# A change to a kernel

A Trainium2 kernel in raw Bass. Each change is traced through the code before it is run; then its result is given, and at the end why.

## The inputs

From the reference program:

~~~python
D_MODEL = 1024
BATCH = 1
SEQ = 512
DEPTH = 1
HEAD_DIM = 64
NSA_HEADS = 8
NSA_KV_GROUPS = 2
NSA_REP = NSA_HEADS // NSA_KV_GROUPS
SB_HEADS = 8
CMP_BLOCK = 32
CMP_STRIDE = 16
CMP_HIDDEN = 2 * HEAD_DIM
SEL_BLOCK = 64
SEL_TOPK = 8
WINDOW = 512
Q_BLOCK = 128
SEL_Q_CHUNK = 64
D_FF = -(-8 * D_MODEL // (3 * 256)) * 256
RMS_EPS = 1e-6
NEG_INF = -1e30
FORCE_PRIORITY = 1e4
ATTN_SCALE = 1.0 / math.sqrt(HEAD_DIM)
NSA_Q_DIM = NSA_HEADS * HEAD_DIM
NSA_KV_DIM = 6 * NSA_KV_GROUPS * HEAD_DIM
NSA_GATE_DIM = 3 * NSA_HEADS
SB_QKV_DIM = 3 * SB_HEADS * HEAD_DIM
MERGE_DIM = 2 * D_MODEL
D_IN = NSA_Q_DIM + NSA_KV_DIM + NSA_GATE_DIM + SB_QKV_DIM + MERGE_DIM
IN_SPLITS = (NSA_Q_DIM, NSA_Q_DIM + NSA_KV_DIM, NSA_Q_DIM + NSA_KV_DIM + NSA_GATE_DIM,
             NSA_Q_DIM + NSA_KV_DIM + NSA_GATE_DIM + SB_QKV_DIM)
PLE_DIM = 256
EPS = 1e-6
GM_WIDTH = 512
GM_GROUPS = 8
GM_CHUNK = 128
HG_HEADS = 4
HG_KEY = 128
HG_VAL = 128
HG_CHUNK = 64
HG_KW = HG_HEADS * HG_KEY
def setup_inputs(seed=0):
    out = dict(first_inputs(seed))
    for name, value in second_inputs(seed + 1).items():
        if name != "x":
            out[name + "_2"] = value
    return out
def setup_inputs(seed=0):
    import zlib
    import numpy as np
    out = dict(_drawn_inputs(seed))
    spreads = {}
    factors = {'cmp_pos_k': 53.061,
     'cmp_pos_v': 7.907,
     'gm_ln_g_2': 23.106,
     'gm_ln_b_2': 41.564,
     'hg_lb_param_2': 21.746,
     'g_ple_2': 6.163}
    for name, (base, spread) in spreads.items():
        noise = np.random.default_rng([zlib.crc32(name.encode()), seed]).standard_normal(out[name].shape)
        drawn = base * np.exp(spread * noise) if base else spread * noise
        out[name] = __import__('jax').numpy.asarray(drawn.astype(out[name].dtype))
    for name, factor in factors.items():
        out[name] = (out[name] * factor).astype(out[name].dtype)
    return out
~~~

## The kernel

This version passes the check below. Parts that the changes do not touch are left out, as marked.

~~~python
from contextlib import ExitStack, contextmanager
import numpy as np
import concourse.bass as bass
from concourse import mybir
ALU = mybir.AluOpType
ACT = mybir.ActivationFunctionType
AX = mybir.AxisListType
F32 = mybir.dt.float32
F32R = mybir.dt.float32r
I32 = mybir.dt.int32
U32 = mybir.dt.uint32
P = 128
D = 1024
KD = D // P
T = 512
NT = T // P
CH = 512
# ... lines 18 to 23 left out
NCMP = (T - CMP_BLOCK) // CMP_STRIDE + 1
# ... lines 25 to 28 left out
EXPERTS, EGROUPS = 32, 4
# ... lines 30 to 32 left out
CAP = 64
SPILL = 16
PAIRS = EXPERTS // 2
SLOTS = (PAIRS + SPILL) * P
NOBODY = 4 * T
# ... lines 38 to 51 left out
        self.after = []
# ... lines 53 to 69 left out
class Build:
# ... lines 71 to 73 left out
        self.block = None
# ... lines 75 to 94 left out
    def sb(self, name, shape, dt=F32):
        return self.ctx.enter_context(self.nc.sbuf_tensor(name, shape, dt))
    def open_work(self):
        self.work = ExitStack()
        self.ctx.callback(self.close_work)
        self.w1flat, self.u_big, self.scr = (
            self.work.enter_context(self.nc.sbuf_tensor(f"{n}_{self.reopened}", [P, k * U], F32, side="right"))
            for n, k in (("w1flat", 8), ("u_big", 13), ("scr", 4)))
        self.reopened += 1
    def open_tail(self):
# ... lines 105 to 107 left out
        def take(name, units, dt=F32):
            return self.work.enter_context(self.nc.sbuf_tensor(f"{name}_tail", [P, units * U], dt, side="right"))
# ... lines 110 to 124 left out
    def parts(self, name, shape):
        return self.area.enter_context(self.nc.sbuf_tensor(name, shape, F32R, side="right"))
    def begin_program(self):
        if self.block is None:
            self.open_program = ExitStack()
            self.block = self.open_program.enter_context(self.nc.Block())
    def end_program(self):
        self.open_program.close()
        self.block = None
    def sem(self, name):
        s = self.nc.alloc_semaphore(name=name)
        self.passing.append(s)
        return s
# ... lines 138 to 169 left out
    a, add = b.a, b.ch.add
# ... lines 171 to 209 left out
        b.c_merge2.append((gates, add(feature_tiles(a[up][0], 0, D), region=next(regions))))
# ... lines 211 to 223 left out
def stage_constants(b):
# ... lines 225 to 230 left out
    b.g1row = b.sb("g1row", [P, D])
    b.g2row = b.sb("g2row", [P, D])
    b.x_back = b.sem("x_back")
def stage_modulation(b):
# ... lines 235 to 240 left out
    loads, x_in, pool_done, cols, cols_out, silu, added, squared, var, root, inv, y_done, turned, raw, summed, mod, mul, ev_a, ev_d = (
        b.sem(f"op_{n}") for n in ("loads", "x", "pool", "cols", "vcol", "silu", "added", "squared", "var", "root", "inv",
                                   "rows", "turn", "raw", "summed", "mod", "mul", "eva", "evd"))
    landed = [b.sem(f"op_piece{k}") for k in range(KD)]
    def piece(k):
        return b.ring[:, k // 2, k % 2 * 2 * D:(k % 2 + 1) * 2 * D]
    with ExitStack() as ps_ctx:
        psv, psc = (ps_ctx.enter_context(nc.psum_tensor(f"op_{n}", [P, CH], F32)) for n in ("v", "c"))
        ps = [ps_ctx.enter_context(nc.psum_tensor(f"op_ps{i}", [P, CH], F32)) for i in range(4)]
        block = ps_ctx.enter_context(nc.Block())
        @block.sync
        def _(sp):
            sp.dma_start(b.x[:], a["x"][0].rearrange("(t p) d -> p t d", p=P)).then_inc(x_in, 16)
# ... lines 254 to 324 left out
        def _(act):
            act.wait_ge(cols_out, 1)
            nc.scalar.activation(b.sc[:], b.vcol[:, VAT_ROWS + KD:VAT_ROWS + 2 * KD], ACT.Silu).then_inc(silu, 1)
            act.wait_ge(x_in, 16)
# ... lines 329 to 344 left out
def stage_norm(b, name, mul, add, made=None, rows_out=None,
               residual_row=None, save=None):
    if made is not None or name in ("n2", "n3", "n4", "n5"):
# ... lines 348 to 350 left out
    sq_a, sq_d, var, root, inv, y_a, y_d, turned, ev_a, ev_d, passd = (
        b.sem(f"{name}_{n}") for n in ("sqa", "sqd", "var", "root", "inv", "ya", "yd", "turn", "eva", "evd", "pass"))
    row, row_in = b.scr[:, 0:D], b.sem(f"{name}_rowin")
    passes = 2 if residual_row is not None else 1
    if rows_out is not None:
        b.open_tail()
        b.rows_saved, b.wr_in = b.sem("rows_saved"), b.sem("wr_in")
        b.wr = b.scr[:, U:2 * U].rearrange("p (k n) -> p k n", k=KD)
        b.wr_clear = b.sem("wr_clear")
# ... lines 360 to 362 left out
    with ExitStack() as ps_ctx:
        ps = [ps_ctx.enter_context(nc.psum_tensor(f"{name}_ps{i}", [P, CH], F32)) for i in range(KD)]
        block = ps_ctx.enter_context(nc.Block())
# ... lines 366 to 440 left out
        mm = nc.tensor.matmul(ps, w[:, k, n0:n0 + P], hT[:, k, :], start=(k == 0), stop=(k == kt - 1))
# ... lines 442 to 444 left out
        mm = nc.tensor.matmul(ps, hT[:, k, t * P:t * P + P], w[:, k, :],
                              start=start and k == 0, stop=stop and k == kt - 1)
# ... lines 447 to 453 left out
class Parts:
    def __init__(self, b, name, units, release=True, wait=None, made=None):
# ... lines 456 to 460 left out
        else:
            self.h = [b.parts(f"{name}_h{i}", [P, KD, T]) for i in range(2)]
            self.w = [[b.parts(f"{name}_w{i}{j}", [P, D]) for j in range(2)] for i in range(2)]
        self.h_hi, self.h_lo, self.hi, self.lo, self.used = (
            b.sem(f"{name}_{n}") for n in ("h_hi", "h_lo", "w_hi", "w_lo", "w_used"))
# ... lines 466 to 514 left out
class Steps:
    def __init__(self, b, name, src, chunks, slot_of, slots, gate_row=None):
        self.b, self.nc, self.src, self.gate_row, self.slot_of, self.slots = b, b.nc, src, gate_row, slot_of, slots
        self.steps = [(k, c, k - k0, k == k1 - 1) for k0, k1, c in chunks for k in range(k0, k1)]
        self.s_hi, self.w_hi, self.lo, self.used, self.scaled = (
            b.sem(f"{name}_{n}") for n in ("s_hi", "w_hi", "lo", "used", "scaled"))
# ... lines 521 to 566 left out
def stage_project1(b):
    nc, a = b.nc, b.a
    b.begin_program()
    b.cmp_in = b.sem("cmp_in")
    b.qT = b.s_a[:, 0:4 * T].rearrange("p (n t) -> p n t", n=4)
    b.sqT = b.s_a[:, 4 * T:8 * T].rearrange("p (n t) -> p n t", n=4)
    b.skT = b.s_a[:, 8 * T:12 * T].rearrange("p (n t) -> p n t", n=4)
    b.sv = b.s_a[:, 12 * T:16 * T].rearrange("p (t n) -> p t n", t=NT)
    b.kk = [b.s_b[:, i * 2 * T:(i + 1) * 2 * T].rearrange("p (g t) -> p g t", g=2) for i in range(2)]
    b.kvc = [b.reg_a[:, (4 + 2 * i) * T:(6 + 2 * i) * T].rearrange("p (g t) -> p g t", g=2) for i in range(2)]
    b.vv = [b.s_b[:, (6 + i) * T:(7 + i) * T].rearrange("p (t n) -> p t n", t=NT) for i in range(2)]
# ... lines 578 to 584 left out
    tiles += [(4, n * P, "T", b.skT[:, n, :]) for n in range(4)]
# ... lines 586 to 590 left out
    direct, ev_a, ev_d, cleared, bias_in, added = (b.sem(f"p1_{n}") for n in ("direct", "eva", "evd", "cleared", "bias", "added"))
    units, unit_of = [], []
    for i, (c, n0, kind, _) in enumerate(tiles):
# ... lines 594 to 597 left out
        elif kind in ("q", "T", "dup"):
# ... lines 599 to 601 left out
    b.early.enter_context(b.parts_area())
# ... lines 603 to 605 left out
    with ExitStack() as ps_ctx:
        ps = [ps_ctx.enter_context(nc.psum_tensor(f"p1_ps{i}", [P, CH], F32)) for i in range(NB)]
        block = b.block
# ... lines 609 to 627 left out
        def _(pe):
            for i, (c, n0, kind, _) in enumerate(tiles):
# ... lines 630 to 632 left out
                if kind in ("q", "T", "dup"):
# ... lines 634 to 658 left out
        def move(eng, copy, scaled, i, done):
# ... lines 660 to 667 left out
            elif kind in ("T", "wide"):
# ... lines 669 to 716 left out
def stage_compress(b):
    nc, a = b.nc, b.a
    mod_sums, mod_flat, mod_cols, mod_rows, moved_cols, moved_rows = (
        b.sem(f"cmp_{n}") for n in ("msums", "mflat", "mcols", "mrows", "mcolout", "mrowout"))
    b.cmp_moved_d, b.cmp_moved_a = b.sem("cmp_oad"), b.sem("cmp_oaa")
# ... lines 722 to 736 left out
    pool, sel, win, hsum, hact, kcp, kco, dchain, sc, scm, expd, shared, pt, pte, o, gsig, vz, kept = (
        b.sem(f"cmp_{n}") for n in ("pool", "sel", "win", "hsum", "hact", "kcp", "kco", "chain", "sc", "scm",
                                    "exp", "shared", "pt", "pte", "o", "gsig", "vz", "kept"))
    slopes = [2.0 ** -(h + 1) for h in range(HEADS)]
    with ExitStack() as ps_ctx:
        def bank(n):
            return ps_ctx.enter_context(nc.psum_tensor(f"cmp_{n}", [P, CH], F32))
        ps_k, ps_h, ps_t, ps_s = bank("k"), bank("h"), [bank("t0"), bank("t1")], [bank("s0"), bank("s1")]
        ps_pos, ps_o, F = ps_t[0], [ps_k, ps_h, *ps_s], [bank("f0"), bank("f1")]
        block = b.block
# ... lines 747 to 760 left out
        row_banks = [ps_k, ps_h, ps_t[1], ps_s[1]]
        @block.tensor
        def _(pe):
# ... lines 764 to 818 left out
            for t in range(NT):
                for g in range(2):
                    at = (t % 2 * 2 + g) * P
                    mm = nc.tensor.transpose(ps_t[t // 2][:, at:at + P], cs[:, t, g * REP:(g + 1) * REP, :].rearrange("p h n -> p (h n)"), b.ident[:])
# ... lines 823 to 831 left out
        def _(dve):
# ... lines 833 to 895 left out
            for i in range(2):
                dve.wait_ge(pt, i + 1)
                nc.vector.tensor_copy(pTc[:, 2 * i:2 * i + 2], ps_t[i][:].rearrange("p (t g q) -> p t g q", t=2, g=2)).then_inc(pte, 1)
# ... lines 899 to 945 left out
def stage_attention(b):
    nc = b.nc
    b.bias = b.u_big[:, 0:HEADS * T].rearrange("p (h k) -> p h k", h=HEADS)
# ... lines 949 to 967 left out
    zero = b.small[:, 41:42]
    dist = wide[1]
    (scored, taken, z_taken, p_soft, masked, chain, p_stick, pt_ready, copied_a, copied_d, pv, o_moved, fac_made, widened,
     spread, shared, y_made, seen, biased) = (b.sem(f"at_{n}") for n in (
# ... lines 972 to 992 left out
    with ExitStack() as ps_ctx:
        def banks(n, k):
            return ps_ctx.enter_context(nc.psum_tensor(f"at_{n}", [P, k, CH], F32))
        ps_s = [banks(f"s{i}", 2) for i in range(2)]
        ps_t = banks("t", 2)
        ps_o = [banks(f"o{i}", 1) for i in range(2)]
        block = b.block
# ... lines 1000 to 1004 left out
        def _(pe):
# ... lines 1006 to 1020 left out
            def turn(g):
# ... lines 1022 to 1028 left out
                for e in range(2):
                    for c in range(units[i][0] + 1):
                        mm = nc.tensor.transpose(ps_t[:, e, c * P:c * P + P], buf(i)[:, e, c * P:c * P + P], b.ident[:])
# ... lines 1032 to 1045 left out
            for s in range(STEPS):
# ... lines 1047 to 1059 left out
                if r is not None:
                    pe.wait_ge(widened, 2 * r + 2)
                    wait_copied(pe, min(s - LAG, N - 1))
                    for kind in range(2):
                        for n in range(4):
                            mm = nc.tensor.matmul(ps_t[:, kind, n * P:n * P + P], wide[kind][:, n * P:n * P + P], b.ident[:],
# ... lines 1066 to 1068 left out
        def _(dve):
# ... lines 1070 to 1074 left out
            def weights(i):
# ... lines 1076 to 1083 left out
                for e in range(2):
                    last = nc.vector.tensor_tensor_scan(out=left[:, e, 0:k][:, ::-1], data0=w[:, e, 0:k][:, ::-1],
                                                        data1=zero.to_broadcast([P, k]), initial=1.0, op0=ALU.mult, op1=ALU.add)
                link(last)
                nc.vector.tensor_tensor(w[:, :, 0:k], left[:, :, 1:k + 1], left[:, :, 0:k], ALU.subtract).then_inc(p_stick, 1)
            link(nc.vector.memset(zero, 0.0))
            for s in range(STEPS):
                i = front(s)
                if i is not None and not stick(i):
# ... lines 1093 to 1100 left out
                    for e in range(2):
                        dve.wait_ge(scored, 2 * i + e + 1)
                        nc.vector.tensor_tensor_reduce(out=buf(i)[:, e, 0:k], in0=ps_s[i % 2][:, e, 0:k],
                                                       in1=b.bias[:, 2 * n + e, T - k:T], scale=-1.0, scalar=3e38, op0=ALU.add,
                                                       op1=ALU.min, accum_out=negm[:, m % 2, e:e + 1]).then_inc(taken, 1)
                r = block_end(s, LAG + 3)
                if r is not None:
# ... lines 1108 to 1111 left out
                    link(nc.vector.tensor_tensor(raw, raw, ps_t[:].rearrange("p b (n q) -> p b n q", n=4), ALU.mult))
# ... lines 1113 to 1119 left out
                if g is not None and stick(back[g]):
# ... lines 1121 to 1124 left out
                    nc.vector.tensor_copy(turned[g % 2][:, :, 0:k], ps_t[:, :, 0:k]).then_inc(copied_d, 1)
# ... lines 1126 to 1138 left out
        def _(act):
            for s in range(STEPS):
# ... lines 1141 to 1156 left out
                if g is not None and not stick(back[g]):
# ... lines 1158 to 1161 left out
                    nc.scalar.copy(turned[g % 2][:, :, 0:k], ps_t[:, :, 0:k]).then_inc(copied_a, 1)
# ... lines 1163 to 1173 left out
        def _(pool):
            pool.wait_ge(b.cmp_used, b.cmp_end)
            nc.gpsimd.iota(dist, pattern=[[1, T]], base=-(T - P), channel_multiplier=-1,
                           allow_small_or_imprecise_dtypes=True).then_inc(seen, 1)
            pool.wait_ge(seen, 1)
            nc.gpsimd.affine_select(out=dist, in_=dist, compare_op=ALU.is_ge, fill=MASKED, base=T - P,
                                    pattern=[[-1, T]], channel_multiplier=1).then_inc(seen, 1)
# ... lines 1181 to 1200 left out
def stage_merge(b, name, chunks, yaT, ybT, mT, x_load=None, h_wait=None):
# ... lines 1202 to 1206 left out
    h_back2 = b.sem("h_back2")
    proj, ready, sig, first, prod, ev = (b.sem(f"{name}_{n}") for n in ("proj", "ready", "sig", "first", "prod", "ev"))
# ... lines 1209 to 1211 left out
    with b.parts_area(), ExitStack() as ps_ctx:
        parts = Parts(b, name, units)
        ps_p, ps_g = ([ps_ctx.enter_context(nc.psum_tensor(f"{name}_{k}{i}", [P, CH], F32)) for i in range(2)] for k in "pg")
        block = b.block
# ... lines 1216 to 1305 left out
def stage_rows_out(b, name, srcT, chunks, gate_row=None):
    nc, a = b.nc, b.a
    kind = {"out1": "mod", "down": "twice", "out2": "rows"}[name]
    if kind == "mod":
        b.close_work()
        b.arena_open = ExitStack()
        b.arena = b.arena_open.enter_context(nc.sbuf_tensor("arena", [P, 26 * U], F32R, side="right"))
# ... lines 1313 to 1335 left out
        mul, add = b.mulcol[:, KD:2 * KD], b.modcol[:, 2 * KD:3 * KD]
# ... lines 1337 to 1339 left out
    ready, added, eps_in, row_in, gained, sq, sqz, root, inv, made, turned, hi, lo, made32, unit_hi, ev_d, late = (
        b.sem(f"{name}_{n}") for n in ("ready", "added", "eps", "row", "gained", "sq", "sqz", "root", "inv", "made", "turned",
                                       "h_hi", "h_lo", "made32", "unit", "evd", "late"))
    if kind == "rows":
        b.rows_saved, b.wr_in = [b.lasting_sem(f"rows_saved{i}") for i in range(3)], b.lasting_sem("wr_in")
        b.wr = b.g1row[:, U:2 * U].rearrange("p (k n) -> p k n", k=KD)
        b.wr_clear = b.sem("wr_clear")
    with ExitStack() as ps_ctx:
        ps = [ps_ctx.enter_context(nc.psum_tensor(f"{name}_ps{i}", [P, CH], F32)) for i in range(8)]
        block = b.block
# ... lines 1350 to 1392 left out
        def _(pool):
            if kind == "rows":
                pool.wait_ge(b.mx_stated, T // HG_CHUNK - 1)
# ... lines 1396 to 1561 left out
    b.end_program()
# ... lines 1563 to 1565 left out
def stage_ffn_up(b):
    nc = b.nc
    b.begin_program()
    guT = b.s_ab[:, 0:KF * T].rearrange("p (k t) -> p k t", k=KF)
    silu, ev = (b.sem(f"up_{n}") for n in ("silu", "ev"))
# ... lines 1571 to 1573 left out
    with ExitStack() as ps_ctx:
        parts = Parts(b, "up", units, made=arena_parts(b))
        ps = [[ps_ctx.enter_context(nc.psum_tensor(f"up_ps{i}{j}", [P, CH], F32)) for j in range(2)] for i in range(4)]
        block = b.block
# ... lines 1578 to 1613 left out
def stage_project2(b):
    nc = b.nc
    b.begin_program()
# ... lines 1617 to 1622 left out
    ev = b.sem("p2_ev")
# ... lines 1624 to 1629 left out
    b.gm_in, b.mixed_in = b.sem("gm_in"), [b.mixed_out[:, i * 2 * U:(i + 1) * 2 * U] for i in (2, 3)]
    z = [b.s_ab[:, (8 + 2 * t) * U:(10 + 2 * t) * U] for t in range(NT)]
    x_made = b.sem("p2_x")
    with ExitStack() as ps_ctx:
        ps = [ps_ctx.enter_context(nc.psum_tensor(f"p2_ps{i}", [P, CH], F32)) for i in range(8)]
        block = b.block
# ... lines 1636 to 1676 left out
def mixed_merge(b):
    nc = b.nc
    NCH, DG = T // HG_CHUNK, CH // GM_GROUPS
# ... lines 1680 to 1703 left out
    (tri, zeroed, chain, centred, squared, var, root, w_turned, wmask, normed, spatial, gated, a_turned, a_moved,
     lbs, e_done, kd, ln, scanned, kde, ebs, ends, k_ready, k_turned, k_moved, att, masked, grown, stated, o_done, o_sq, o_var,
     o_root, o_normed, b_turned, b_moved, moved, proj, used_up, sig, prod, merged) = (
        b.sem(f"mx_{n}") for n in (
# ... lines 1708 to 1712 left out
    with ExitStack() as ps_ctx:
        F = [ps_ctx.enter_context(nc.psum_tensor(f"mx_f{i}", [P, CH], F32)) for i in range(2)]
        H = [ps_ctx.enter_context(nc.psum_tensor(f"mx_h{i}", [P, CH], F32)) for i in range(6)]
        block = b.block
# ... lines 1717 to 2062 left out
def save_product(b, sp, i):
    sp.wait_ge(b.ple_out, i + 1)
    sp.dma_start(b.pw_dram[:, i * CH:(i + 1) * CH], b.pw_stage[i]).then_inc(b.pw_saved, 16)
def stage_router(b):
# ... lines 2067 to 2077 left out
    short, keep, listed = Area(b.u_big), Area(b.g1row), Area(b.g2row)
# ... lines 2079 to 2081 left out
    b.tokf = b.sb("tokf", [P, SLOTS // P])
    b.tok_first = b.sb("tok_first", [P, 1], U32)
    b.key = b.sb("tok_key", [P, 2 * NT])
    b.share = b.sb("share", [P, SLOTS // P])
    b.spill = b.sb("spill", [P, SPILL + 1], I32)
    b.tok_dram = nc.dram_tensor("tok_list", (SLOTS, 2), F32).ap()
    b.pw_dram = nc.dram_tensor("pw_saved", (P, 8 * U), F32).ap()
    b.ple_w = b.w1flat[:, 0:4 * U].rearrange("p (k n) -> p k n", k=2)
    prow = b.w1flat[:, 4 * U:6 * U].rearrange("p (t n) -> p t n", t=NT)
    b.pT = b.w1flat[:, 6 * U:8 * U].rearrange("p (k t) -> p k t", k=2)
    stage = nc.alloc_sbuf_tensor_at("pw_stage", [P, 4 * U], F32, offset=b.y_at)
    b.pw_stage = ([stage[:, i * U:(i + 1) * U] for i in range(4)] + [b.u_big[:, i * U:(i + 1) * U] for i in (6, 7)]
                  + [b.scr[:, i * U:(i + 1) * U] for i in (1, 2)])
    NE = EGROUPS + EXPERTS
    lgT, lg, tg, ohg = short.take(T), short.take(NT, NE), short.take(NT, EGROUPS), short.take(NT, EGROUPS)
    eg, sel, both, tt = short.take(NT, EGROUPS), short.take(NT, EXPERTS), short.take(NT + 1, EXPERTS), short.take(2 * NT, EXPERTS)
    (mg, pg, m1, m2, e2, r2, s1), at_rank = (short.take(NT) for _ in range(7)), short.take(2 * NT)
    before, join, zeros, io64 = short.take(P), short.take(NE), short.take(2 * P), short.take(CAP)
    by_rank = short.take(2 * NT, CAP)
    values = short.take(2 * NT * 2 * 2 * PAIRS).rearrange("p (i j v s) -> p i j v s", i=2 * NT, j=2, v=2)
    b.io32, b.io16, b.A = keep.take(EXPERTS), keep.take(SPILL), keep.take(EXPERTS)
    b.oh, b.rank = keep.take(2 * NT, EXPERTS), keep.take(NT + 1, EXPERTS)
    b.toks, b.entry = listed.take(2 * P), listed.take(2 * NT, 2)
    b.over, b.spf, b.slotf = listed.take(NT, EXPERTS), listed.take(SPILL), listed.take(2 * NT)
    b.X, b.Xi, b.B = (listed.take(EXPERTS) for _ in range(3))
    b.picks = listed.take(2 * NT, EXPERTS)
# ... lines 2108 to 2121 stand in the diff
            sp.dma_start(b.ple_w, feature_tiles(a["w_ple_2"][0], 0, D)).then_inc(p_in, 16)
            sp.wait_ge(b.rows_saved[0], 32)
            sp.wait_ge(b.rows_saved[1], 16)
            sp.wait_ge(b.rows_saved[2], 16)
            load_expert(b, sp, 6)
            sp.wait_ge(pool, 10)
            sp.dma_start(b.tok_dram.rearrange("(b s) o -> b (s o)", s=P), zeros[0:SLOTS // P, :]).then_inc(zero, 16)
            sp.wait_ge(logits, 1)
# ... lines 2130 to 2136 stand in the diff
                nc.gpsimd.iota(out, pattern=pattern, base=base, channel_multiplier=cm,
                               allow_small_or_imprecise_dtypes=True).then_inc(pool, 1)
            iota(io32, [[1, EXPERTS]])
            for k in range(2):
                iota(b.entry[:, k * NT:(k + 1) * NT, 0], [[P, NT]], cm=1)
                iota(b.key[:, k * NT:(k + 1) * NT], [[P, NT]], cm=1, base=-NOBODY)
            nc.gpsimd.memset(before, 1.0).then_inc(pool, 1)
            g.wait_ge(pool, 6)
            nc.gpsimd.affine_select(out=before, in_=before, compare_op=ALU.is_gt, fill=0.0, base=0,
                                    pattern=[[1, P]], channel_multiplier=-1).then_inc(pool, 1)
            iota(io64, [[1, CAP]])
            nc.gpsimd.memset(both[:, NT, :], 0.0).then_inc(pool, 1)
            nc.gpsimd.memset(zeros, 0.0).then_inc(pool, 1)
            iota(b.A, [[CAP, EXPERTS]])
            iota(b.io16, [[1, SPILL]])
        @block.tensor
        def _(pe):
            pe.wait_ge(b.wr_in, 32)
            for k in range(KD):
# ... lines 2156 to 2171 stand in the diff
            pe.wait_ge(pool, 10)
            pe.wait_ge(masks, 1)
            nc.tensor.matmul(ps_r[:, 0:(NT + 1) * EXPERTS], before, both.rearrange("p t e -> p (t e)"),
                             start=True, stop=False, skip_group_check=True)
            for d in range(1, NT + 1):
                mm = nc.tensor.matmul(ps_r[:, d * EXPERTS:(NT + 1) * EXPERTS], b.ones[:],
                                      both[:, 0:NT + 1 - d, :].rearrange("p t e -> p (t e)"),
                                      start=False, stop=(d == NT), skip_group_check=True)
            mm.then_inc(ranks, 1)
            early_product(nc, b, pe, ps_p[2], 2).then_inc(b.ple_done, 1)
            pe.wait_ge(placed, 3)
            for i in range(2 * NT):
                for j in range(2):
                    mm = nc.tensor.matmul(ps_t[64 * j:64 * j + 64, 0:2 * PAIRS], by_rank[:, i, :],
                                          values[:, i, j].rearrange("p v s -> p (v s)"), start=(i == 0), stop=(i == 2 * NT - 1))
            mm.then_inc(lists, 1)
            early_product(nc, b, pe, ps_p[3], 3).then_inc(b.ple_done, 1)
        @block.scalar
        def _(act):
            for k in range(2):
                act.wait_ge(p_turned, k + 1)
                nc.scalar.copy(b.pT[:, k, :], ps_p[k][:]).then_inc(p_moved, 1)
            act.wait_ge(expin, 1)
            nc.scalar.activation(eg, eg, ACT.Exp).then_inc(expd, 1)
            act.wait_ge(expin, 2)
            nc.scalar.activation(e2, e2, ACT.Exp).then_inc(expd, 1)
            for i in range(4):
                act.wait_ge(b.ple_done, i + 1)
                keep_product(nc, b, ps_p[i], i).then_inc(b.ple_out, 1)
        @block.vector
        def _(dve):
# ... lines 2203 to 2216 left out
            nc.vector.tensor_tensor(join, b.ident[:, 0:NE], b.ident[:, 64:64 + NE], ALU.add).then_inc(joined, 1)
            dve.wait_ge(logits, 1)
            nc.vector.tensor_copy(lgT, ps_l[:]).then_inc(lg_out, 1)
            dve.wait_ge(pool, 10)
            dve.wait_ge(turned_in, 1)
            link(nc.vector.tensor_copy(lg, ps_lt[:, 0:NT * NE].rearrange("p (t n) -> p t n", t=NT)))
            gl, el = lg[:, :, 0:EGROUPS], lg[:, :, EGROUPS:NE]
# ... lines 2224 to 2230 left out
            first_max(sel, EXPERTS, m1, oh1)
            link(nc.vector.scalar_tensor_tensor(out=sel, in0=oh1, scalar=-3e30, in1=sel, op0=ALU.mult, op1=ALU.add))
            first_max(sel, EXPERTS, m2, oh2)
            nc.vector.tensor_tensor(both[:, 0:NT, :], oh1, oh2, ALU.add).then_inc(masks, 1)
            nc.vector.tensor_tensor(e2, m2, m1, ALU.subtract).then_inc(expin, 1)
            paired = oh.rearrange("p i (s j) -> p i s j", j=2)
            def spread(v, which):
                return nc.vector.tensor_tensor(values[:, :, :, which, :].rearrange("p i j s -> p i s j"), paired,
                                               v.unsqueeze(2).unsqueeze(3).to_broadcast([P, 2 * NT, PAIRS, 2]), ALU.mult)
            spread(b.key[:], 0).then_inc(placed, 1)
            dve.wait_ge(expd, 2)
            link(nc.vector.tensor_reduce(pg, eg, AX.X, ALU.add))
            link(nc.vector.tensor_scalar(r2, e2, 1.0, None, ALU.add))
            link(nc.vector.tensor_tensor(r2, r2, pg, ALU.mult))
            link(nc.vector.reciprocal(b.weight[:, 0:NT], r2))
            link(nc.vector.tensor_tensor(b.weight[:, NT:2 * NT], b.weight[:, 0:NT], e2, ALU.mult))
            spread(b.weight[:], 1).then_inc(placed, 1)
            nc.vector.tensor_copy(b.entry[:, :, 1], b.weight[:])
            dve.wait_ge(ranks, 1)
            link(nc.vector.tensor_copy(b.rank, ps_r[:, 0:(NT + 1) * EXPERTS].rearrange("p (t n) -> p t n", t=NT + 1)))
            for k in range(2):
                last = nc.vector.tensor_tensor(tt[:, k * NT:(k + 1) * NT, :], oh[:, k * NT:(k + 1) * NT, :], b.rank[:, 0:NT, :], ALU.mult)
            link(last)
            link(nc.vector.tensor_reduce(at_rank, tt, AX.X, ALU.add))
# ... lines 2255 to 2264 stand in the diff
    link(nc.vector.tensor_scalar(X, cnt, float(CAP), None, ALU.is_gt))
    for more in range(CAP + P, T, P):
        link(nc.vector.scalar_tensor_tensor(out=X, in0=cnt, scalar=float(more), in1=X, op0=ALU.is_gt, op1=ALU.add))
    link(nc.vector.tensor_tensor_scan(out=Xi, data0=X, data1=X, initial=0.0, op0=ALU.add, op1=ALU.bypass))
    link(nc.vector.tensor_tensor(B, Xi, X, ALU.subtract))
    link(nc.vector.tensor_scalar(B, B, float(P), float(PAIRS * P - CAP), ALU.mult, ALU.add))
    link(nc.vector.tensor_tensor(B, B, A, ALU.subtract))
    link(nc.vector.tensor_scalar(over, rank, float(CAP), None, ALU.is_ge))
    wideA, wideB = (v.unsqueeze(1).to_broadcast([P, NT, EXPERTS]) for v in (A, B))
    link(nc.vector.tensor_tensor(over, over, wideB, ALU.mult))
    link(nc.vector.tensor_tensor(over, over, rank, ALU.add))
    link(nc.vector.tensor_tensor(over, over, wideA, ALU.add))
    for k in range(2):
        last = nc.vector.tensor_tensor(b.picks[:, k * NT:(k + 1) * NT, :], b.oh[:, k * NT:(k + 1) * NT, :], over, ALU.mult)
    link(last)
    link(nc.vector.tensor_reduce(b.slotf, b.picks, AX.X, ALU.add))
    nc.vector.tensor_copy(b.slot[:], b.slotf).then_inc(slots_, 1)
    link(nc.vector.tensor_tensor(cmp_, Xi.unsqueeze(1).to_broadcast([P, SPILL, EXPERTS]),
                                 b.io16.unsqueeze(2).to_broadcast([P, SPILL, EXPERTS]), ALU.is_le))
    link(nc.vector.tensor_reduce(b.spf, cmp_, AX.X, ALU.add))
    link(nc.vector.tensor_scalar(b.spf, b.spf, float(EXPERTS - 1), None, ALU.min))
    nc.vector.tensor_copy(b.spill[:, 0:SPILL], b.spf)
    link(nc.vector.tensor_copy(b.spill[:, SPILL:SPILL + 1], Xi[:, EXPERTS - 1:EXPERTS]))
    nc.vector.sem_inc(b.spilled, 1)
# ... lines 2289 to 2321 left out
        mm = nc.tensor.transpose(ps[k // 4][:, k % 4 * P:k % 4 * P + P], xg[:, k::KD], ident)
# ... lines 2323 to 2347 left out
def weigh_high(nc, b, ps, share, halves=range(2)):
    for h in halves:
        last = nc.scalar.activation(b.y_hi[:, h * CH:(h + 1) * CH], ps[h][:], ACT.Copy, scale=share)
    return last
def weigh_low(nc, b, ps, share, halves=range(2)):
    for h in halves:
        cols = slice(h * CH, (h + 1) * CH)
        last = nc.vector.scalar_tensor_tensor(out=b.y_lo[:, cols], in0=ps[h][:], scalar=share, in1=b.y_hi[:, cols].bitcast(F32),
                                              op0=ALU.mult, op1=ALU.subtract)
    return last
def send_home(nc, b, bank, i):
    t, cols = i // 2, slice(i % 2 * CH, (i % 2 + 1) * CH)
    pick = b.pick[:, t * P:t * P + P]
    nc.tensor.matmul(bank[:], pick, b.y_hi[:, cols], start=True, stop=False)
    return nc.tensor.matmul(bank[:], pick, b.y_lo[:, cols], start=False, stop=True)
def add_home(nc, b, bank, i):
    x = b.x[:, i // 2, i % 2 * CH:(i % 2 + 1) * CH]
    return nc.vector.tensor_tensor(x, x, bank[:], ALU.add)
def stage_experts(b):
    nc, a = b.nc, b.a
    HOME = 2 * NT
    xfull, turned, xt, h1, h3, silu, hm, h_turned, hmt, y_done, high, low, places, picked, home, added = (
        b.sem(f"ex_{n}") for n in ("x", "turn", "xt", "h1", "h3", "silu", "hm", "hturn", "hmt", "y", "high", "low", "places",
                                   "picked", "home", "added"))
    b.last_in, slots_, scat, chain = b.sem("last_in"), b.sem("ex_slots"), b.sem("ex_scat"), b.sem("ex_chain")
    b.list_back, b.spilled = b.sem("list_back"), b.sem("ex_spilled")
    y_last, high_last, low_last = b.sem("ex_ylast"), b.sem("ex_highlast"), b.sem("ex_lowlast")
    w2_rest = [b.sem(f"ex_w2rest{j}") for j in range(2)]
    LAST = PAIRS - 1
    expert_work(b)
    pg = [b.wbuf[i].rearrange("p (k n) -> p k n", k=KD // 2) for i in (7, 8)]
    b.pw = b.wbuf[6].rearrange("p (t n) -> p t n", t=NT)
    b.frow = b.scr[:, U:3 * U]
    fin = Finish(b, pg)
    with ExitStack() as ps_ctx:
# ... lines 2383 to 2393 stand in the diff
                save_product(b, sp, i)
            sp.wait_ge(b.ple_done, 2 * NT)
            load_expert(b, sp, 8)
            for m in range(len(b.wbuf), 6 * PAIRS):
                if m == 3 * len(b.wbuf):
                    sp.wait_ge(scat, 16 * 2 * NT)
                    sp.dma_start(b.toks[0:SLOTS // P, :], b.tok_dram.rearrange("(b s) o -> b (s o)", s=P)).then_inc(b.list_back, 16)
                s, i, _ = W_ORDER[m - len(b.wbuf)]
                sp.wait_ge((h1, h3, y_done)[i], s + 1)
                if m < 6 * PAIRS - 2:
                    load_expert(b, sp, m)
            for g in range(2):
                for j in range(2):
                    m = W_AT[LAST, 2, j]
                    (view, dram), fs = expert_matrix(b, m), slice(g * KE // 2, (g + 1) * KE // 2)
                    sp.dma_start(view[:, fs, :], dram[:, fs, :]).then_inc(w2_rest[j] if g else b.wfull[m % len(b.wbuf)], 16)
            sp.wait_ge(h1, PAIRS)
            for i in range(2):
                sp.dma_start(pg[i], feature_tiles(a["w_pg_2"][0], 0, D)[:, i * KD // 2:(i + 1) * KD // 2, :]).then_inc(fin.pg_in[i], 16)
            sp.wait_ge(b.pw_saved, 16 * 2 * NT)
            sp.dma_start(b.frow, a["g_final_2"].partition_broadcast(P)).then_inc(fin.row_in, 16)
            sp.dma_start(b.wbuf[6], b.pw_dram).then_inc(fin.pw_in, 16)
            sp.wait_ge(y_done, LAST)
            sp.wait_ge(h3, PAIRS)
            spill.sync(sp, spill.count(sp))
            fin.sync(sp)
# ... lines 2420 to 2427 stand in the diff
                else:
                    nc.gpsimd.indirect_dma_start(b.xg, None, b.rows_dram,
                                                 bass.IndirectOffsetOnAxis(b.tok_first[:], 0)).then_inc(xfull, 16)
                if s == 0:
                    nc.gpsimd.iota(b.place, pattern=[[1, T]], base=0, channel_multiplier=0,
# ... lines 2433 to 2438 stand in the diff
            spill.pool(pool, spill.count(pool))
        @block.tensor
        def _(pe):
            def turn(s):
                pe.wait_ge(xfull, 16 * (s + 1))
                turn_rows(nc, ps_x, b.xg, b.ident[:]).then_inc(turned, 1)
            def pair(ps, s, i, ks, cols):
                views = []
                for j in range(2):
                    m = W_AT[s, i, j]
                    wait_expert(b, pe, m)
                    views.append(expert_matrix(b, m)[0])
                return expert_pair(nc, ps, b.hmT if i == 2 else b.xT[:, s % 2], views, ks, KE if i == 2 else KD, cols)
            def back(s):
                pe.wait_ge(low, s + 1)
                pe.wait_ge(picked, s + 1)
                for i in range(HOME):
                    if i >= 6:
# ... lines 2457 to 2462 stand in the diff
                if s == PAIRS:
                    n_spill = spill.count(pe)
                if s < PAIRS:
                    pe.wait_ge(xt, s + 1)
                    if s:
                        pe.wait_ge(silu, s)
                    pair(ps_h1, s, 0, range(KD // 2), slice(0, CH))
                if s:
                    pe.wait_ge(hm, s)
                    if s >= 2:
                        pe.wait_ge(added, HOME * (s - 2) + 1)
                    for f in range(KE):
                        mm = nc.tensor.transpose(ps_t[:, f * P:(f + 1) * P], b.hm[:, f::KE], b.ident[:])
                    mm.then_inc(h_turned, 1)
                if s < PAIRS:
                    pair(ps_h1, s, 0, range(KD // 2, KD), slice(0, CH)).then_inc(h1, 1)
                if s >= 2:
                    pe.wait_ge(added, HOME * (s - 1))
                if s:
                    pe.wait_ge(hmt, s)
                if 0 < s < PAIRS:
                    for h in range(2):
                        mm = pair(ps_y[h], s - 1, 2, range(KE), slice(h * CH, (h + 1) * CH))
                    mm.then_inc(y_done, 1)
                if s + 1 < PAIRS:
                    turn(s + 1)
                if s < PAIRS:
                    if s == 0:
                        pe.wait_ge(b.ple_out, 2 * NT)
                    pair(ps_h3, s, 1, range(KD), slice(0, CH)).then_inc(h3, 1)
# ... lines 2493 to 2495 left out
            for g in range(2):
# ... lines 2497 to 2499 left out
                for h in range(2):
                    mm = pair(ps_y[h], LAST, 2, range(g * KE // 2, (g + 1) * KE // 2), slice(h * CH, (h + 1) * CH))
                    if g:
                        mm.then_inc(y_last, 1)
            pe.wait_ge(picked, PAIRS)
            for i, bank in last_home:
                pe.wait_ge(low_last, i % 2 + 1)
                if bank is ps_y[0]:
                    pe.wait_ge(low_last, 2)
                send_home(nc, b, bank, i).then_inc(home, 1)
            fin.tensor(pe, lambda t: pe.wait_ge(added, HOME * LAST + (3, 4, 6, 8)[t]))
        @block.vector
        def _(dve):
            def x_in(s):
                dve.wait_ge(turned, s + 1)
                if s >= 2:
                    dve.wait_ge(h3, s - 1)
                rows_in(nc, b, b.xT[:, s % 2], ps_x).then_inc(xt, 1)
            def add_all(s):
                for i in range(HOME):
                    dve.wait_ge(home, HOME * s + i + 1)
                    if s:
                        dve.wait_ge(added, HOME * (s - 1) + i + 1)
                    add_home(nc, b, ps_home[i], i).then_inc(added, 1)
            n = [0]
            def link(ins):
# ... lines 2526 to 2533 stand in the diff
                    n_spill = spill.count(dve)
                if s:
                    dve.wait_ge(silu, s)
                    dve.wait_ge(h3, s)
                    if s >= 2:
                        dve.wait_ge(h_turned, s - 1)
                    nc.vector.tensor_tensor(b.hm, b.hs, ps_h3[:], ALU.mult).then_inc(hm, 1)
                if s >= 2:
                    add_all(s - 2)
                if s:
                    dve.wait_ge(h_turned, s)
                    if s >= 2:
                        dve.wait_ge(y_done, s - 1)
                    nc.vector.tensor_copy(b.hmT, ps_t[:].rearrange("p (f s) -> p f s", f=KE)).then_inc(hmt, 1)
                if s + 1 < PAIRS:
                    x_in(s + 1)
                if s == PAIRS:
                    spill.vector(dve, n_spill)
                if s:
                    nc.vector.tensor_scalar(b.pick[:], b.place, b.tokf[:, s - 1:s], None, ALU.is_equal).then_inc(picked, 1)
                if 0 < s < PAIRS:
                    dve.wait_ge(high, s)
                    weigh_low(nc, b, ps_y, b.share[:, s - 1:s]).then_inc(low, 1)
            for h in range(2):
                dve.wait_ge(high_last, h + 1)
                weigh_low(nc, b, ps_y, b.share[:, LAST:PAIRS], [h]).then_inc(low_last, 1)
# ... lines 2560 to 2564 left out
        @block.scalar
        def _(act):
            for i in range(4, 2 * NT):
                act.wait_ge(b.ple_done, i + 1)
                keep_product(nc, b, ps_early[i - 4], i).then_inc(b.ple_out, 1)
            for s in range(PAIRS + 1):
                if s == PAIRS:
                    n_spill = spill.count(act)
                if s == 0:
                    act.wait_ge(b.pw_saved, 16 * 2 * NT)
                if s < PAIRS:
                    act.wait_ge(h1, s + 1)
                    if s:
                        act.wait_ge(hm, s)
                    nc.scalar.activation(b.hs, ps_h1[:], ACT.Silu).then_inc(silu, 1)
                if 0 < s < PAIRS:
                    act.wait_ge(y_done, s)
                    if s >= 2:
                        act.wait_ge(home, HOME * (s - 1))
                    weigh_high(nc, b, ps_y, b.share[:, s - 1:s]).then_inc(high, 1)
            spill.scalar(act, n_spill)
            act.wait_ge(home, HOME * LAST)
            for h in range(2):
                act.wait_ge(y_last, h + 1)
                weigh_high(nc, b, ps_y, b.share[:, LAST:PAIRS], [h]).then_inc(high_last, 1)
# ... lines 2590 to 2595 stand in the diff
        self.ps_home = ps_x + ps_h + ps_c + ps_y
        (self.wfull, self.idx, self.go, self.xfull, self.turned, self.xt, self.h_done, self.silu, self.hm, self.y_done, self.high,
         self.l_turned, self.l_out, self.low, self.home, self.added, self.done) = (
            b.sem(f"sp_{n}") for n in ("w", "idx", "go", "x", "turn", "xt", "h", "silu", "hm", "y", "high", "lturn", "lout", "low",
                                       "home", "added", "done"))
        self.stage = b.sb("spill_idx", [P, 1], U32)
        self.mine = b.sb("spill_mine", [P, 2])
        self.w = spill_views(b)
    def count(self, eng):
        eng.wait_ge(self.b.spilled, 1)
        return eng.value_load(self.b.spill[0:1, SPILL:SPILL + 1], min_val=0, max_val=SPILL)
    def each(self, eng, n, body):
        with eng.If(n > 0):
            with eng.Fori(0, n) as j:
                body(j)
    def sync(self, sp, n):
        def body(j):
            sp.wait_ge(self.done, j + 1)
            e = sp.value_load(self.b.spill[0:1, bass.ds(j, 1)], min_val=0, max_val=EXPERTS - 1)
            for view, dram in zip(self.w, expert_weights(self.b, e)):
                sp.dma_start(view, dram).then_inc(self.wfull, 16)
        self.each(sp, n, body)
    def pool(self, pool, n):
        b, nc = self.b, self.nc
        def body(j):
# ... lines 2621 to 2623 left out
            nc.gpsimd.tensor_copy(self.mine[:, 1:2], b.share[:, bass.ds(j + PAIRS, 1)]).then_inc(self.idx, 1)
# ... lines 2625 to 2628 left out
    def tensor(self, pe, n):
        b, nc = self.b, self.nc
        def body(j):
            pe.wait_ge(self.done, j + 1)
            pe.wait_ge(b.list_back, 16)
            for i in range(2):
                mm = nc.tensor.transpose(self.ps_c[0][:, i * P:(i + 1) * P], b.toks[:, i::2], b.ident[:])
# ... lines 2636 to 2642 left out
            expert_out(nc, self.ps_y, self.w[2], b.hm, P).then_inc(self.y_done, 1)
# ... lines 2644 to 2649 left out
    def vector(self, dve, n):
        b, nc = self.b, self.nc
        def body(j):
            dve.wait_ge(self.l_turned, j + 1)
            for i, dst in enumerate((b.tok, b.tokf, b.share)):
                at = i // 2 * P + PAIRS
                last = nc.vector.tensor_copy(dst[:, PAIRS:], self.ps_c[0][:, at:at + SPILL])
# ... lines 2657 to 2664 left out
            weigh_low(nc, b, self.ps_y, self.mine[:, 1:2]).then_inc(self.low, 1)
# ... lines 2666 to 2673 left out
    def scalar(self, act, n):
        b, nc = self.b, self.nc
        def body(j):
# ... lines 2677 to 2679 left out
            weigh_high(nc, b, self.ps_y, self.mine[:, 1:2]).then_inc(self.high, 1)
            act.wait_ge(self.done, j + 2)
        self.each(act, n, body)
class Finish:
    def __init__(self, b, pg):
# ... lines 2685 to 2702 left out
        (self.row_in, self.eps_in, self.squared, self.rooted, self.inverted, self.turned, self.hi, self.lo, self.w_hi,
         self.w_lo, self.ready, self.gate, self.prod, self.added, self.sq0, self.low_in, self.sq1, self.rooted2, self.inverted2,
         self.rowed, self.out_d, self.out_a, self.stored) = (
            b.sem(f"fi_{n}") for n in ("row", "eps", "sq", "root", "inv", "turn", "hi", "lo", "whi", "wlo", "ready", "gate",
                                       "prod", "added", "sq0", "low", "sq1", "root2", "inv2", "rowed", "outd", "outa", "stored"))
        self.pg_in = [b.sem(f"fi_pg{i}") for i in range(2)]
        self.pw_in = b.sem("fi_pw")
# ... lines 2710 to 2894 left out
def build(nc, a, out, stop=99):
    with ExitStack() as ctx:
        ctx.enter_context(nc.allow_non_contiguous_dma(reason="small vectors"))
        b = Build(nc, ctx, a, out)
        plan_weights(b)
        b.rows_dram = nc.dram_tensor("normed_rows", (T, D), F32).ap()
        b.h_back, b.h_saved = b.sem("h_back"), b.sem("h_saved")
# ... lines 2902 to 2905 left out
        guT = b.s_ab[:, 0:KF * T].rearrange("p (k t) -> p k t", k=KF)
# ... lines 2907 to 2949 left out
def kernel(**inputs):
# ... lines 2951 to 2958 left out
    out = nc.dram_tensor("out", (1, T, D), F32, kind="ExternalOutput").ap()
# ... lines 2960 to 2962 left out
~~~

## The check

Each version is built for the chip and then run in the instruction-level simulator with its race detector on. The run must end, and the outputs must be finite and agree with the reference within bounds. A version can fail by a data race, a semaphore race, a deadlock, NaN or inf, wrong values, a read of memory that it has not written, or a refusal by the build. The simulator fills memory that was never written with NaN and refuses most reads of bytes that still belong to an earlier tile.

## Change 1, to the kernel above

~~~diff
--- before.py
+++ after.py
@@ -2108,14 +2108,17 @@
     io32, oh = b.io32, b.oh
     oh1, oh2 = oh[:, 0:NT, :], oh[:, NT:2 * NT, :]
     pool = b.sem("ro_pool")
+    listed = b.listed = b.sem("ro_listed")
     logits, joined, turned_in, lg_out, chain, expin, expd, ranks, masks, zero, lists, placed, p_in, p_turned, p_moved = (
         b.sem(f"ro_{n}") for n in ("logits", "joined", "tlogits", "lgout", "chain", "expin", "expd", "ranks", "masks", "zero",
                                    "lists", "placed", "pin", "pturn", "pmoved"))
+    b.list_zero = zero
     b.ple_done, b.ple_out, b.pw_saved = b.lasting_sem("ro_ple"), b.lasting_sem("ro_pleout"), b.lasting_sem("ro_pwsaved")
     with ExitStack() as ps_ctx:
         ps_l, ps_lt, ps_r, ps_t = (ps_ctx.enter_context(nc.psum_tensor(f"ro_{n}", [P, CH], F32)) for n in ("l", "lt", "r", "t"))
         ps_p = [ps_ctx.enter_context(nc.psum_tensor(f"ro_p{i}", [P, CH], F32)) for i in range(4)]
-        block = ps_ctx.enter_context(nc.Block())
+        b.begin_program()
+        block = b.block
         @block.sync
         def _(sp):
             sp.dma_start(prow, a["p_2"][0, 0].rearrange("(t p) n -> p t n", p=P)).then_inc(p_in, 16)
@@ -2130,7 +2133,6 @@
             load_expert(b, sp, 7)
             for i in range(4):
                 save_product(b, sp, i)
-            sp.wait_ge(zero, 16)
         @block.gpsimd
         def _(g):
             def iota(out, pattern, cm=0, base=0):
@@ -2156,16 +2158,16 @@
                 half = slice(64 * (k % 2), 64 * (k % 2) + 64)
                 mm = nc.tensor.matmul(ps_l[half, :], b.wr[:, k, :], b.hT[:, k, :], start=(k < 2), stop=(k >= KD - 2))
             mm.then_inc(logits, 1)
+            pe.wait_ge(joined, 1)
+            pe.wait_ge(lg_out, 1)
+            for t in range(NT):
+                mm = nc.tensor.matmul(ps_lt[:, t * NE:(t + 1) * NE], lgT[:, t * P:t * P + P], join, start=True, stop=True)
+            mm.then_inc(turned_in, 1)
             pe.wait_ge(p_in, 32)
             for k in range(2):
                 for t in range(NT):
                     mm = nc.tensor.transpose(ps_p[k][:, t * P:t * P + P], prow[:, t, k * P:k * P + P], b.ident[:])
                 mm.then_inc(p_turned, 1)
-            pe.wait_ge(joined, 1)
-            pe.wait_ge(lg_out, 1)
-            for t in range(NT):
-                mm = nc.tensor.matmul(ps_lt[:, t * NE:(t + 1) * NE], lgT[:, t * P:t * P + P], join, start=True, stop=True)
-            mm.then_inc(turned_in, 1)
             pe.wait_ge(p_moved, 2)
             for i in range(2):
                 early_product(nc, b, pe, ps_p[i], i).then_inc(b.ple_done, 1)
@@ -2255,10 +2257,11 @@
             nc.vector.tensor_tensor(by_rank, wide(at_rank, CAP), io64.unsqueeze(1).to_broadcast([P, 2 * NT, CAP]),
                                     ALU.is_equal).then_inc(placed, 1)
             dve.wait_ge(lists, 1)
-            nc.vector.tensor_scalar(b.tok_first[:], ps_t[:, 0:1], float(NOBODY), float(T - 1), ALU.add, ALU.min)
+            nc.vector.tensor_scalar(b.tok_first[:], ps_t[:, 0:1], float(NOBODY), float(T - 1), ALU.add, ALU.min).then_inc(listed, 1)
             nc.vector.tensor_scalar(b.tok[:, 0:PAIRS], ps_t[:, 0:PAIRS], float(NOBODY), None, ALU.add)
             nc.vector.tensor_scalar(b.tokf[:, 0:PAIRS], ps_t[:, 0:PAIRS], float(NOBODY), None, ALU.add)
-            nc.vector.tensor_copy(b.share[:, 0:PAIRS], ps_t[:, PAIRS:2 * PAIRS])
+            nc.vector.tensor_copy(b.share[:, 0:PAIRS], ps_t[:, PAIRS:2 * PAIRS]).then_inc(listed, 1)
+            dve.wait_ge(listed, 2)
 def spill_slots(b, dve, link, slots_):
     nc, X, Xi, A, B, over, rank = b.nc, b.X, b.Xi, b.A, b.B, b.over, b.rank[:, 0:NT, :]
     cnt, cmp_ = b.rank[:, NT, :], b.hmT.rearrange("p f s -> p (f s)").rearrange("p (a e) -> p a e", a=SPILL)
@@ -2383,11 +2386,11 @@
         ps_x, ps_y = ([ps_ctx.enter_context(nc.psum_tensor(f"ex_{n}{i}", [P, CH], F32)) for i in range(2)] for n in "xy")
         ps_h1, ps_h3, ps_t, ps_c = (ps_ctx.enter_context(nc.psum_tensor(f"ex_{n}", [P, CH], F32)) for n in ("h1", "h3", "t", "c"))
         ps_home = [ps_t, ps_c, ps_x[0], ps_x[1], ps_y[0], ps_y[1], ps_c, ps_x[0]]
-        ps_early = [ps_h3, ps_c, ps_y[0], ps_y[1]]
+        ps_early = [ps_h3, ps_y[0], ps_y[1], ps_c]
         last_home = [(0, ps_x[0]), (2, ps_x[1]), (1, ps_y[0]), (3, ps_y[1]), (4, ps_h1), (5, ps_h3), (6, ps_t), (7, ps_c)]
         spill = Spill(b, ps_x, [ps_h1, ps_h3], ps_y, [ps_t, ps_c])
         fin.banks = [ps_h1, ps_h3, ps_t, ps_c] + ps_x + ps_y
-        block = ps_ctx.enter_context(nc.Block())
+        block = b.block
         @block.sync
         def _(sp):
             for i in range(4, 2 * NT):
@@ -2420,8 +2423,11 @@
         @block.gpsimd
         def _(pool):
             nc.gpsimd.memset(fin.eps, EPS).then_inc(fin.eps_in, 1)
+            pool.wait_ge(b.listed, 1)
             for s in range(PAIRS):
                 if s:
+                    if s == 1:
+                        pool.wait_ge(b.listed, 2)
                     pool.wait_ge(turned, s)
                     nc.gpsimd.indirect_dma_start(b.xg, None, b.rows_dram, bass.IndirectOffsetOnAxis(b.tok[:, s:s + 1], 0),
                                                  bounds_check=T - 1, oob_is_err=False).then_inc(xfull, 16)
@@ -2433,6 +2439,7 @@
                                    allow_small_or_imprecise_dtypes=True).then_inc(places, 1)
                 if s == 1:
                     pool.wait_ge(slots_, 1)
+                    pool.wait_ge(b.list_zero, 16)
                     for i in range(2 * NT):
                         nc.gpsimd.indirect_dma_start(b.tok_dram, bass.IndirectOffsetOnAxis(b.slot[:, i:i + 1], 0),
                                                      b.entry[:, i, :], None).then_inc(scat, 16)
@@ -2457,6 +2464,12 @@
                         pe.wait_ge(added, HOME * s + i - 4)
                     send_home(nc, b, ps_home[i], i).then_inc(home, 1)
             for i in range(4, 2 * NT):
+                if i == 4:
+                    pe.wait_ge(b.ple_out, 2)
+                if i == 6:
+                    pe.wait_ge(b.listed, 2)
+                if i == 7:
+                    pe.wait_ge(b.ple_out, 4)
                 early_product(nc, b, pe, ps_early[i - 4], i).then_inc(b.ple_done, 1)
             turn(0)
             for s in range(PAIRS + 1):
@@ -2526,8 +2539,9 @@
                 n[0] += 1
                 ins.then_inc(chain, 1)
                 dve.wait_ge(chain, n[0])
+            dve.wait_ge(b.list_zero, 16)
+            x_in(0)
             spill_slots(b, dve, link, slots_)
-            x_in(0)
             dve.wait_ge(places, 1)
             for s in range(PAIRS + 1):
                 if s == PAIRS:
@@ -2590,6 +2604,7 @@
             def wait_added(t):
                 act.wait_ge(added, HOME * LAST + (3, 4, 6, 8)[t])
             fin.scalar(act, wait_added)
+    b.end_program()
 class Spill:
     def __init__(self, b, ps_x, ps_h, ps_y, ps_c):
         self.b, self.nc, self.ps_x, self.ps_h, self.ps_y, self.ps_c = b, b.nc, ps_x, ps_h, ps_y, ps_c
~~~

### Trace

1. Hunks in order.
 - Router setup: new semaphore `ro_listed`; `zero` exposed as `b.list_zero`; the private block is replaced by `b.begin_program()`.
 - Router sync: `sp.wait_ge(zero, 16)` removed.
 - Router PE: the `ps_lt` matmuls move ahead of the `prow` transposes.
 - Router DVE: `listed` reaches 1 at `tok_first` and 2 at `share`, followed by a wait for 2.
 - Experts setup: `ps_early` reordered to h3, y0, y1, c; `block = b.block`.
 - Experts Pool: waits `listed` 1, then 2 at `s == 1`, and `list_zero` before the scatter.
 - Experts PE: waits on `ple_out` 2, `listed` 2 and `ple_out` 4 before the early products.
 - Experts DVE: `list_zero` wait, with `x_in(0)` moved before `spill_slots`.
 - End: `b.end_program()`.

2. What went away. Two blocks become one program, so the join of the five engines between router and experts is gone. Each sync wait made in the router used to hold for every engine in the experts. Sync's router waits are `rows_saved[0]` 32, `[1]` 16, `[2]` 16, `pool` 10, `logits` 1, the waits inside `save_product`, and the deleted `zero` 16. Each needs a new carrier to whichever engine relied on it.

3. PSUM banks, taking allocation in declaration order: router l, lt, r, t, p0..p3 are banks 0..7; experts x0, x1, y0, y1, h1, h3, t, c are banks 0..7. Do the early products overwrite unread banks?
 - i=4 writes h3, bank 5, which is p1. ACT's second `keep_product` reads it; `ple_out` 2 closes that, and p0 (bank 4, later h1) with it.
 - i=5 writes y0, bank 2, which is `ps_r`. DVE copies it to `b.rank` through `link` before the third `placed`, and PE passed `placed` 3 before the list matmuls.
 - i=6 writes y1, bank 3, which is `ps_t`. Its four DVE readers end with the `share` copy; the Trainium skill's TensorE page calls the DVE queue strict FIFO, so `listed` 2 covers all four.
 - i=7 writes c, bank 7, which is p3; `ple_out` 4 closes it, and p2 too.
 - `turn(0)` writes x0 and x1, banks 0 and 1, which are `ps_l` and `ps_lt`. The `lgT` copy signals `lg_out`, which PE waits for; the `lg` copy is linked before `masks`, which PE also waits for.

4. Moved PE group. Could it deadlock? DVE raises `joined` without visible dependence on `p_moved`, then waits `logits`, which PE raises first, then raises `lg_out`. ACT's `pT` copies need `p_turned`, which now comes later, and nothing before them needs `pT`. No cycle appears.

5. Token lists. `b.tok_first` is read by the Pool DMA at s=0 after `listed` 1, whose increment is on its writer. `b.tok[:, 1]` is read at s=1 after `listed` 2. `b.share` reaches ACT through `y_done`, behind `hmt`, which DVE raises after writing `share`. `listed` has one incrementing engine and at most 2 increments, so no different increment can satisfy its waits.

6. The zero DMA. It reads `zeros` (columns 1448..1703 of `u_big` by the takes) and writes `tok_dram`. The scatter waits `list_zero` 16. `x_in(0)` and the later DVE writes also wait for it. The positions of `b.xg`, `b.place` and `fin.eps` are in lines left out, so an overlap there cannot be judged.

7. `x_in(0)` before `spill_slots`. It waits `turned` 1, from PE, which waits `xfull` 16, from Pool at s=0; Pool needs only `listed` 1 for that. Pool's later `slots_` wait is at s=1, after the s=0 issue. PE can go on to `ps_h1` while DVE makes slots. No loop.

8. PE and ACT in the first expert trip. At s=0 PE waits `xt` 1, runs `ps_h1`, then waits `ple_out` 8 before `ps_h3`, which holds product 4. ACT waits `pw_saved` 128 before writing `b.hs`. Sync reaches all eight saves because ACT makes outputs 5..8 before that wait. A middle trip, s=8, uses the unchanged waits. At s=16 the spill counts wait `spilled`, raised by DVE at the end of `spill_slots`.

9. Now the DRAM row table. The s=0 Pool instruction is `indirect_dma_start(b.xg, None, b.rows_dram, ... b.tok_first ...)`. Its source `normed_rows` is filled by earlier DMAs signalling `rows_saved`, a `lasting_sem` made so that its counts outlive the earlier program. The only printed waits on it are sync's, before `load_expert(b, sp, 6)`. Formerly these finished before the router block ended, so every gather followed the saves. Who carries that to Pool now?

10. Follow `listed` 1 backwards. `tok_first` waits `lists`, from PE. PE waits `placed` 3, `ranks` order, `masks`, `pool` 10, `p_moved` 2, `lg_out`, `joined`, `p_in` 32 and `wr_in` 32. `p_in` comes from the `prow` and `ple_w` loads, both issued by sync before the `rows_saved` waits. `pool` comes from Pool's own iotas and memsets. `expd`, `p_moved` and `ple_out` come from ACT, whose router body is fully printed and waits only on PE and DVE counts. `wr_in` is a separate load semaphore. No printed edge passes through sync after its `rows_saved` waits.

11. Could `list_zero` do it? The zero DMA is issued after those waits, so `zero` 16 does imply the saves landed. DVE waits for it only after it raised `listed`, and Pool waits for it only at s=1, after the s=0 gather has gone out and after the s=1 gather was issued. The s=1 gather follows `turned` 1, which is PE after `xfull`, again without sync. Only later gathers, after the `list_zero` wait, are covered.

12. Could a queue or the program boundary close it? The Trainium skill's DMA page says DMAs are ordered only by the completion semaphore, and placing them on the same queue does not substitute. The deleted `sp.wait_ge(zero, 16)` and the router's own `rows_saved` waits show that the passing kernel does not count on a block's end to land DMAs. The body of `early_product` and fourteen lines of the router's DVE stream are left out; a `rows_saved` wait there could restore the edge, and none is shown.

13. Weighing. PSUM reuse, token lists, scatter and the moved `x_in(0)` close on printed lines. The first gathers of `normed_rows` have no printed order after sync's `rows_saved` waits. A race on that DRAM tensor is expected to be reported first, though the data may in practice have landed. The remaining doubt is in the unseen lines.

Verdict before the run: it fails with a data race (chance of passing: 33 in 100).

### Result

The version failed with a data race.

~~~text
RaceCondition: Single-core race (core 0)
READ(g1row) without proper synchronization with prior op WRITE(g1row) which is Pool instruction #64, but this READ is only synchronized with Pool instructions through #63.
Prior Instruction I-9625 :  PL Iota out=[dt.float32@g1row_set+48:[[1024, 128], [1, 32]]] pattern=[[64, 32]] base=0 channel_multiplier=0  update:S[ro_pool]++1
Current Instruction I-12150 : DVE TensorTensor wait:S[ex_chain]>=7 out=[dt.float32@g2row_set+488:[[1024, 128], [1, 32]]] in=[dt.float32@g2row_set+488:[[1024, 128], [1, 32]], dt.float32@g1row_set+48:[[1024, 128], [1, 32]]] op=AluOpType.subtract  update:S[ex_chain]++1
~~~

## Trying a fix

The message says that DVE's subtraction of `A` in `spill_slots` (I-12150) reads what Pool's iota (I-9625, #64) writes, while DVE is ordered only after Pool #63. `keep` puts `b.A` at 32 + 16 = 48, and [[64, 32]] is `iota(b.A, [[CAP, EXPERTS]])`. Its `ro_pool` increment is the 11th, `b.io16` the 12th; every printed wait stops at 10, the `zeros` memset. Replacing the router's private block by `b.begin_program()` removed the join that covered both. DVE needs `pool` 12; the router's DVE end has that semaphore and precedes both reads. The same lost join leaves the first gathers of `rows_dram` without a printed edge from the `rows_saved` waits. `list_zero` 16 follows those waits, so moving Pool's wait before the loop supplies it.

~~~diff
--- before.py
+++ after.py
@@ -2263,4 +2263,5 @@
             nc.vector.tensor_copy(b.share[:, 0:PAIRS], ps_t[:, PAIRS:2 * PAIRS]).then_inc(listed, 1)
             dve.wait_ge(listed, 2)
+            dve.wait_ge(pool, 12)
 def spill_slots(b, dve, link, slots_):
     nc, X, Xi, A, B, over, rank = b.nc, b.X, b.Xi, b.A, b.B, b.over, b.rank[:, 0:NT, :]
@@ -2425,4 +2426,5 @@
             nc.gpsimd.memset(fin.eps, EPS).then_inc(fin.eps_in, 1)
             pool.wait_ge(b.listed, 1)
+            pool.wait_ge(b.list_zero, 16)
             for s in range(PAIRS):
                 if s:
@@ -2440,5 +2442,4 @@
                 if s == 1:
                     pool.wait_ge(slots_, 1)
-                    pool.wait_ge(b.list_zero, 16)
                     for i in range(2 * NT):
                         nc.gpsimd.indirect_dma_start(b.tok_dram, bass.IndirectOffsetOnAxis(b.slot[:, i:i + 1], 0),
~~~

The printed Pool body makes exactly 12 increments and waits only on its own sixth, so `pool` 12 is reachable and covers `b.A` and `b.io16`. The zero DMA needs only sync's router waits, none on an expert gather, so the earlier `list_zero` wait should close no cycle. The remaining risk is another dependence that the lost join covered, at buffers placed in left-out lines such as `b.xg` or `fin.eps`. Passing looks more likely than not. Chance of passing: 72 in 100.

The patched version passed the check.

The pass confirms that `pool` 12 gives DVE the order on `b.A` that it lacked, and that the added waits close no cycle; no chip run was made. Moving the `list_zero` wait was not tested alone. It orders the first gathers after sync's `rows_saved` waits, but also holds them for the zero DMA, giving up that overlap. `dve.wait_ge(pool, 12)` could also stand just before `spill_slots`, with the semaphore kept on `b`. "The zero DMA needs only sync's router waits" also rests on the left-out body of `load_expert`.

## Why change 1 failed

The rule that decides the case: a cross-engine read must be ordered after the write has completed, for example by a wait that reaches the increment of the writer or of a later compute instruction on the writer's engine, directly or through other waits, or by a join of the engines. In the passing kernel the router's own `Block` ended between the tables and their reader, and merging the programs removed that join. On a chip the iota is issued before the s=0 gather, which the read follows, but the skill pages give Pool issue order no completion order across Q7 cores; harm is unclear, not run.

The trace in hindsight. The outcome was reached by a wrong cause. Step 9 chose the gather from `normed_rows`; step 13, "A race on that DRAM tensor is expected to be reported first", is false: the pair is in `g1row`, Pool against DVE. Step 2 listed only sync's waits, so `pool` 10 was never held against twelve `ro_pool` increments; steps 7 and 8 pass over `spill_slots` without asking who orders `b.A` and `io16`. Steps 10 to 12 rested on left-out lines. Step 12 also miscounts them: besides lines 2203 to 2216, lines 2224 to 2230 of the router's DVE stream are left out, twenty-one in all. In the failing run the reported read comes after `x_in(0)`, hence after the s=0 gather, and no race was reported on that gather; the printed lines give it no edge after sync's `rows_saved` waits. The patched version adds one, so its pass does not show whether the edge was needed. The PSUM, scatter and deadlock closures stand: the bank numbers, `zeros` columns and 128 recount correctly.

To carry over. When two blocks are merged into one program, list every product of the first that the second reads, and find what now orders each reader after the write, directly or through other engines. Where that is a count, compare the highest value waited for with the number of the write, here 10 against 11 and 12.
